# A change to a kernel

A Trainium2 kernel in raw Bass. Each change is traced through the code before it is run; then its result is given, and at the end why.

## The inputs

From the reference program:

~~~python
D_MODEL = 1024
BATCH = 1
SEQ = 512
DEPTH = 2
HEAD_DIM = 64
NSA_HEADS = 8
NSA_KV_HEADS = 2
NSA_GROUP = NSA_HEADS // NSA_KV_HEADS
SB_HEADS = 8
CMP_BLOCK = 32
CMP_STRIDE = 16
SLC_BLOCK = 64
SLC_TOPK = 16
WINDOW = 512
WIN_QBLOCK = 128
SLC_QCHUNK = 64
SB_QBLOCK = 128
D_FF = 2816
CONV_WIDTH = 3
ROPE_THETA = 10000.0
RMS_EPS = 1e-6
NEG_INF = -1e30
FORCE_BONUS = 1e4
NSA_WIDTH = NSA_HEADS * HEAD_DIM
KV_WIDTH = NSA_KV_HEADS * HEAD_DIM
SB_WIDTH = SB_HEADS * HEAD_DIM
IN_SPLITS = (NSA_WIDTH, 6 * KV_WIDTH, 3 * NSA_HEADS, 3 * SB_WIDTH, 2 * D_MODEL)
IN_WIDTH = sum(IN_SPLITS)
DEPTH_2 = 1
NA_HEADS = 8
NA_WIDTH = NA_HEADS * HEAD_DIM
NA_ROWS = 8
NA_COLS = 16
GRID_W = 64
DIL_PAIRS = ((128, 1), (512, 4), (2048, 16))
NB_GROUPS = len(DIL_PAIRS)
NB_HEADS_PER_GROUP = 4
NB_HEADS = NB_GROUPS * NB_HEADS_PER_GROUP
NB_WIDTH = NB_HEADS * HEAD_DIM
ALIBI_MAX_EXP = 8.0
LOCAL_QBLOCK = 64
N_IN = 3 * NA_WIDTH + 3 * NB_WIDTH + 2 * D_MODEL
NORM_EPS = 1e-6
def setup_inputs(seed=0):
    out = dict(first_inputs(seed))
    for name, value in second_inputs(seed + 1).items():
        if name != "x":
            out[name + "_2"] = value
    return out
def setup_inputs(seed=0):
    import zlib
    import numpy as np
    out = dict(_drawn_inputs(seed))
    spreads = {}
    factors = {'ck_pe': 28.492,
     'ck_b1': 48.519,
     'cv_pe': 4.859,
     'cv_b1': 7.888,
     'conv_b': 4.051,
     'g_post_ffn': 3.237,
     'ffn1_pre_g_2': 3.345,
     'ffn1_post_g_2': 4.931,
     'na_rpb_2': 2.773,
     'mix_post_g_2': 2.782,
     'ffn2_pre_g_2': 3.945,
     'ffn2_post_g_2': 5.8}
    for name, (base, spread) in spreads.items():
        noise = np.random.default_rng([zlib.crc32(name.encode()), seed]).standard_normal(out[name].shape)
        drawn = base * np.exp(spread * noise) if base else spread * noise
        out[name] = jnp.asarray(drawn.astype(out[name].dtype))
    for name, factor in factors.items():
        out[name] = (out[name] * factor).astype(out[name].dtype)
    return out
~~~

## The kernel

This version passes the check below. Parts that the changes do not touch are left out, as marked.

~~~python
import concourse.bass as bass
from concourse import mybir
from contextlib import ExitStack
import numpy as np
P = 128
T = 512
D = 1024
KT = D // P
TT = T // P
HD = 64
FF = 2816
FT = FF // P
# ... lines 13 to 52 left out
        to, (at, n) = (c, CONST_COLS[name]) if name in CONST_COLS else (c2, CONST2_COLS[name])
# ... lines 54 to 83 left out
def build(nc, A, consts, consts2, toep, out):
# ... lines 85 to 89 left out
    with ctx:
        def sem(name):
            return ctx.enter_context(nc.semaphore(name))
        def keep(name, shape, dt=f32):
            return ctx.enter_context(nc.sbuf_tensor(name, shape, dt))
# ... lines 95 to 100 left out
        negones = keep("negones", [P, P])
# ... lines 102 to 115 left out
        ident = C("ident")
        class Region:
            def __enter__(self):
                self.stack = ExitStack()
                self.stack.__enter__()
                return self
            def get(self, name, shape, dt=f32):
                return self.stack.enter_context(nc.sbuf_tensor(name, shape, dt))
            def __exit__(self, *a):
                self.stack.__exit__(*a)
        with Region() as r:
            branch = r.get("branch", [P, KT, T])
        hh = keep("hh", [P, KT, T], f32r)
        hl = keep("hl", [P, KT, T], f32r)
        with Region() as r:
            cosT = r.get("cosT", [P, T])
            sinT = r.get("sinT", [P, T])
            convc = r.get("convc", [P, CONVN])
            peT = r.get("peT", [P, DEPTH * 2, CMPL])
            cb1 = r.get("cb1", [P, DEPTH])
            with Region() as q:
                a1hi = q.get("a1hi", [P, FT, T], f32r)
                a1lo = q.get("a1lo", [P, FT, T], f32r)
            with Region() as q:
                posi = q.get("posi", [P, T], i32)
                ang = q.get("ang", [P, T])
                trn = q.get("trn", [P, T])
                trr = q.get("trr", [P, T])
                crows = q.get("crows", [88, 4, P])
                perows = q.get("perows", [CMPL, DEPTH * 2, P])
                xin = q.get("xin", [P, TT, D])
                grows = q.get("grows", [GAINS * KT, P])
            with Region() as q:
                onhi = q.get("onhi", [P, 4, T], f32r)
                onlo = q.get("onlo", [P, 4, T], f32r)
                with Region() as n:
                    nqT = n.get("nqT", [P, 4, T])
                    kT = n.get("kT", [P, 4, T])
                    kcT = n.get("kcT", [P, 2, NCMP])
                    vc = n.get("vc", [NCMP, 2, HD])
                    nv = n.get("nv", [P, TT, 4 * HD])
                    gate = n.get("gate", [P, TT, 24])
                    cs = n.get("cs", [P, 32, NCMP])
                    cstat = n.get("cstat", [P, 3, 32])
                    nstat = n.get("nstat", [P, 3, 64])
                    with Region() as m:
                        kvA = m.get("kvA", [P, 2, T])
                        kvB = m.get("kvB", [P, 2, T])
                        w1 = m.get("w1", [P, 2, CMPL, HD])
                        w2 = m.get("w2", [P, HD])
                        hid = m.get("hid", [P, 2 * NCMP])
# ... lines 167 to 172 stand in the diff
                oshi = q.get("oshi", [P, 4, T], f32r)
# ... lines 174 to 180 stand in the diff
                    ylo = n.get("ylo", [P, KT, T], f32r)
                    ga = n.get("ga", [P, T])
                    gb = n.get("gb", [P, T])
        with Region() as r:
            with Region() as q:
                a2hi = q.get("a2hi", [P, FT, T], f32r)
                a2lo = q.get("a2lo", [P, FT, T], f32r)
            with Region() as q:
                cst2 = q.get("cst2", [P, CONST2_N])
                tab = q.get("tab", [P, 8, 8, BAND])
                with Region() as n:
                    bqT = n.get("bqT", [P, 3, 2, T])
                    bkT = n.get("bkT", [P, 3, 2, T])
                    with Region() as m:
                        bv0 = m.get("bv0", [P, 7, 4 * HD])
                        bv = m.get("bv", [P, 2, TT, 4 * HD])
                obhi = q.get("obhi", [P, 6, T], f32r)
                oblo = q.get("oblo", [P, 6, T], f32r)
                with Region() as n:
                    aqT = n.get("aqT", [P, 4, T])
                    akT = n.get("akT", [P, 4, T])
                oahi = q.get("oahi", [P, 4, T], f32r)
                oalo = q.get("oalo", [P, 4, T], f32r)
                with Region() as n:
                    ob = n.get("ob", [P, 6, T])
                with Region() as n:
                    av = n.get("av", [P, 7, 8 * HD])
                    with Region() as m:
                        bstat = m.get("bstat", [P, 3, 48])
                        lse = m.get("lse", [P, 48])
                        with Region() as k:
                            dtab0 = k.get("dtab0", [P, 4, 3 * P])
                            dtab = k.get("dtab", [P, 8, P])
                            bP = k.get("bP", [P, 3, 2, WIN])
                            bPT = k.get("bPT", [P, 2, 2, WIN])
                        with Region() as k:
                            lseT = k.get("lseT", [4, 3, T])
                            alp = k.get("alp", [4, 3, T])
                            mz = k.get("mz", [4, 2, T])
                    with Region() as m:
                        avT = m.get("avT", [P, 4, T])
                        namask_bf = m.get("namask_bf", [P, 3, 32], bf16)
                        aP = m.get("aP", [P, 3, 2, WIN])
                        aPT = m.get("aPT", [P, 2, 2, WIN])
                        astat = m.get("astat", [P, 3, 32])
                with Region() as n:
                    y2hi = n.get("y2hi", [P, KT, T], f32r)
                    y2lo = n.get("y2lo", [P, KT, T], f32r)
                    ga2 = n.get("ga2", [P, T])
                    gb2 = n.get("gb2", [P, T])
        with Region() as r:
            ostage = r.get("ostage", [P, TT, D])
        def C2(name):
            at, n = CONST2_COLS[name]
            return cst2[:, at:at + n]
        pair = [ctx.enter_context(nc.psum_tensor(f"pair{i}", [P, 2, 512], f32)) for i in range(4)]
        bank = [pair[i // 2][:, i % 2, :] for i in range(8)]
        RSTD = bank[4]
        SQUARES = bank[5]
        NORM = [bank[6], bank[7]]
        YSUM = bank[6]
        w_loaded = [sem("w_loaded0"), sem("w_loaded1")]
        hi_ready = sem("hi_ready")
        lo_ready = sem("lo_ready")
        tile_done = sem("tile_done")
        dve_read = sem("dve_read")
        SEMS = {}
        for name in """const_in const2_in start_in table_in pos_in gains_in zeros_set toep_zero toep_filled
            start_x gains_t gains_set tables_t tables_copied ang_ready sin_done tables_ready negones_set
            x_ready sq_done sq_used sum_done rstd_done h_set hh_ready h_ready
            rs_ready rope_done k_exchanged cmp_in kvAB_ready v_ready v_ready_dve gateT_set gate_t gate_ready
            cmp_hid cmp_act cmp_out cmp_ready cs_done cs_masked cs_exp cs_probs
            nsa_scores nsa_max nsa_exp nsa_scaled nsa_transposed nsa_copied nsa_pv nsa_ohi nsa_ofree
            sqk_act sqk_dve z_done l_done L_ready Ls_ready arg_done w_ready spv_done so_hi so_lo
            gates_set y_set y2_hi y_ready
            aff_done conv_done gelu_done act_mul act_hi_done act_ready
            aqk_act aqk_dve av_turned av_act av_dve tab_in namask_set na_scores na_biased na_exp na_scaled na_transposed na_copied na_pv na_ohi na_ofree
            bqk_act bqk_dve dtab_set dil_scores dil_biased dil_exp dil_scaled dil_transposed dil_copied dil_pv ob_copied ln_done lse_ready lseT_done lseT_ready mx_ready aexp_done
            alpha_ready alpha_b alpha_used ob_hi ob_ready out_t out_ca out_cd out_st""".split():
            SEMS[name] = sem(name)
        S = type("Named", (), SEMS)
        NSA = [step for t in range(4) for step in [(t, None, None)] + [(t, b, i) for b in range(2) for i in range(TT)]]
        NSA_SCORES = [k for k, step in enumerate(NSA) if step[1] is not None]
# ... lines 264 to 272 stand in the diff
        NA_UNITS = [(DEPTH * VL + u // 2, u % 2) for u in range(47, 53)]
        def dil_cols(k, g, t, tiles):
            by_head = bstat[:, k, 16 * g + 8 * t:16 * g + 8 * t + 8].rearrange("p (h i) -> p h i", i=TT)
            return by_head[:, :, tiles[0]:tiles[-1] + 1]
        block = ctx.enter_context(nc.Block())
        w_in, w_in2 = A["w_in"], A["w_in_2"]
        @block.sync
        def _(sp):
            def unit(v, s, parts):
                sp.wait_ge(lo_ready, 2 * v + s + 1)
                for dst, src in parts:
                    sp.dma_start(dst, src).then_inc(w_loaded[s], 16)
            def wide(W, c0, s):
                src = W.rearrange("(k p) c -> p k c", p=P)[:, :, bass.ds(c0, 256)]
                dst = raw[:, s, :].rearrange("p (k c) -> p k c", k=8)
                return [(dst[:, 0:4], src[:, 0:4]), (dst[:, 4:8], src[:, 4:8])]
            def twin(Wa, ca, Wb, cb, s):
                dst = raw[:, s, :].rearrange("p (k t c) -> p k t c", k=8, t=2)
                return [(dst[:, :, i], W.rearrange("(k p) c -> p k c", p=P)[:, :, bass.ds(c, P)])
                        for i, (W, c) in enumerate(((Wa, ca), (Wb, cb)))]
            def half_rows(W, m, half, s):
                src = W[half * FH * P:(half + 1) * FH * P, bass.ds(m * P, P)].rearrange("(k p) c -> p k c", p=P)
                dst = raw[:, s, 0:FH * P].rearrange("p (k c) -> p k c", k=FH)
                return [(dst[:, 0:6], src[:, 0:6]), (dst[:, 6:FH], src[:, 6:FH])]
            def gated(W, c0, Wp, kp, m, s):
                dst = raw[:, s, 0:(KT + kp) * P].rearrange("p (k c) -> p k c", k=KT + kp)
                return [(dst[:, 0:KT], W.rearrange("(k p) c -> p k c", p=P)[:, :, bass.ds(c0, P)]),
                        (dst[:, KT:KT + kp], Wp.rearrange("(k p) c -> p k c", p=P)[:, :, bass.ds(m * P, P)])]
            sp.dma_start(cst[:, :], consts).then_inc(S.const_in, 16)
            for i in range(TT):
                sp.dma_start(xin[:, i, :], A["x"][0, i * P:(i + 1) * P, :]).then_inc(S.start_in, 16)
            sp.dma_start(posi[:, :], A["positions"].broadcast_to([P, T])).then_inc(S.pos_in, 16)
            norms = [("g_pre_mix", 0), ("g_post_mix", 0), ("g_pre_ffn", 0), ("g_post_ffn", 0),
                     ("g_pre_mix", 1), ("g_post_mix", 1), ("g_pre_ffn", 1), ("g_post_ffn", 1),
                     ("ffn1_pre_g_2", 0), ("ffn1_post_g_2", 0), ("mix_pre_g_2", 0), ("mix_post_g_2", 0),
                     ("ffn2_pre_g_2", 0), ("ffn2_post_g_2", 0)]
            for n, (name, l) in enumerate(norms):
                sp.dma_start(grows[n * KT:(n + 1) * KT, :], A[name][l].rearrange("(k p) -> k p", p=P)).then_inc(S.gains_in, 16)
            with sp.Fori(0, DEPTH) as l:
                v0 = l * VL
                W = w_in[l]
                for i in range(2):
                    unit(v0, i, wide(W, 256 * i, i))
                unit(v0 + 1, 0, wide(W, 512, 0))
                unit(v0 + 1, 1, twin(W, 768, W, 1024, 1))
                unit(v0 + 2, 0, twin(W, 896, W, 1152, 0))
                sp.wait_ge(S.x_ready, KT * (2 * l + 1))
                sp.wait_ge(S.tables_ready, 1)
                for kv, name in enumerate(("ck", "cv")):
                    for d in range(2):
                        sp.dma_start(w1[d * HD:(d + 1) * HD, kv], A[name + "_w1"][l].rearrange("(p d) h -> d p h", d=HD)).then_inc(S.cmp_in, 16)
# ... lines 324 to 394 left out
        def _(act):
# ... lines 396 to 484 left out
            with act.Fori(0, DEPTH) as l:
# ... lines 486 to 533 left out
                act.wait_ge(S.cmp_out, l + 1)
                act.activation(kcT[:, 0], bank[4][:, 0:NCMP], ACT.Copy)
                for g in range(2):
                    act.activation(kcT[(1 - g) * HD:(2 - g) * HD, 1], bank[4][g * HD:(g + 1) * HD, 0:NCMP], ACT.Copy)
                act.activation(vc[:, :, :], bank[4][0:NCMP, 64:192].rearrange("p (a c) -> p a c", a=2), ACT.Copy).then_inc(S.cmp_ready, 1)
                sb_qk(1, 1)
                for s in range(2):
                    tile(v0 + 5, s, 0)
                    act.activation(sv[:, 0:2, s * 256:(s + 1) * 256], bank[2 * s][:, :].rearrange("p (i c) -> p i c", i=2), ACT.Copy).then_inc(S.sqk_act, 1)
                    upper(v0 + 6, s)
                    if s == 0:
                        act.wait_ge(S.cs_masked, l + 1)
                        act.activation(cs[:, :, :], cs[:, :, :], ACT.Exp).then_inc(S.cs_exp, 1)
                def nsa_exp(a):
                    i = NSA[NSA_SCORES[a]][2]
                    w = (i + 1) * P
                    act.wait_ge(S.nsa_max, NA_ * l + a + 1)
                    if a >= 3:
                        act.wait_ge(S.nsa_transposed, NK * l + NSA_SCORES[a - 3] + 1)
                    for hf in range(2):
                        o = act.activation(nP[:, a % 3, hf, 0:w], pair[a % 2][:, hf, 0:w], ACT.Exp,
                                           bias=nstat[:, 0, 2 * a + hf:2 * a + hf + 1], accum_out=nstat[:, 1, 2 * a + hf:2 * a + hf + 1])
                    o.then_inc(S.nsa_exp, 1)
                def nsa_copy(k):
                    w = (NSA[k][2] + 1) * P
                    act.wait_ge(S.nsa_transposed, NK * l + k + 1)
                    if k >= 2:
                        act.wait_ge(S.nsa_pv, NK * l + k - 1)
                    act.activation(nPT[:, k % 2, :, 0:w], pair[2][:, :, 0:w], ACT.Copy).then_inc(S.nsa_copied, 1)
                def nsa_upper(t):
                    act.wait_ge(S.nsa_pv, NK * l + 9 * t + 9)
                    act.activation(onhi[:, t], bank[6 + t % 2][:, :], ACT.Copy).then_inc(S.nsa_ohi, 1)
                nsa_exp(0)
                for k in range(NK):
                    if k in NSA_AT:
                        if NSA_AT[k] + 1 < NA_:
                            nsa_exp(NSA_AT[k] + 1)
                        nsa_copy(k)
                    if k % 9 == 2 and k > 9:
                        nsa_upper(k // 9 - 1)
                nsa_upper(3)
                act.preload_act_table_set("natural_log_exp_and_others")
                def sb_softplus(n):
                    w = sb_step(n)[2]
                    e = sE[n % 2][:, :, 0:w]
                    act.wait_ge(S.z_done, SBN * l + n + 1)
                    if n >= 2:
                        act.wait_ge(S.L_ready, SBN * l + n - 1)
                    act.activation(e, pair[n % 3][:, :, 0:w], ACT.Abs)
                    act.drain()
                    act.activation(e, e, ACT.Exp, scale=-1.0)
# ... lines 585 to 591 stand in the diff
                    if n + 1 < SBN:
                        sb_softplus(n + 1)
                    w = sb_step(n)[2]
                    act.wait_ge(S.arg_done, SBN * l + n + 1)
# ... lines 596 to 603 stand in the diff
                out_proj(v0 + 14, 0, 4 * l + 1)
                pre_norm(4 * l + 2, 2 * l + 1)
                with act.Fori(0, FH) as i:
                    for s in range(2):
                        v = v0 + 16 + i
                        f = 2 * i + s
                        for mt, dst in ((0, tg), (1, tu)):
                            tile(v, s, mt)
                            if mt == 1:
                                upper(v + 1, s)
                            act.wait_ge(S.act_ready, FT * l + f + 1)
                            at = 176 * l + f + FT * mt
                            act.activation(dst[:, 0], bank[2 * s + mt][:, :], ACT.Identity,
                                           bias=convc[:, bass.ds(at + 132, 1)], scale=convc[:, bass.ds(at + 88, 1)]).then_inc(S.aff_done, 1)
                        act.wait_ge(S.conv_done, 2 * FT * l + 2 * f + 1)
                        act.activation(tg[:, 1], tg[:, 0], ACT.Gelu_apprx_tanh).then_inc(S.gelu_done, 1)
                        act.wait_ge(S.act_mul, FT * l + f + 1)
                        act.activation(a1hi[:, bass.ds(f, 1)].rearrange("p o t -> p (o t)"), tu[:, 1], ACT.Copy).then_inc(S.act_hi_done, 1)
                down(v0 + 27, 0, 4 * l + 3)
                pre_norm(4 * l + 4, 2 * l + 2)
            act.wait_ge(S.toep_zero, 16)
            act.dma_start(bass.AP(tensor=toep.tensor, offset=1, ap=[[TOEP, 120], [BAND + 1, 16], [1, 31]]),
                          bass.AP(tensor=A["na_rpb_2"].tensor, offset=0, ap=[[31, 120], [0, 16], [1, 31]])).then_inc(S.toep_filled, 16)
            v2 = DEPTH * VL
            zero = lambda c: 0
            def ffn2(u0, n, m, f0):
                if n > 4 * DEPTH:
                    pre_norm(n, m)
                with act.Fori(0, FH) as i:
                    for q in range(2):
                        v, s = v2 + i + (u0 + q) // 2, (u0 + q) % 2
                        f = f0 + 2 * i + q
                        tile(v, s, 0)
                        act.wait_ge(S.act_ready, f + 1)
                        act.activation(tg[:, 0], bank[2 * s][:, :], ACT.Silu).then_inc(S.gelu_done, 1)
                        upper(v + 1, s)
                        act.wait_ge(S.act_mul, f + 1)
                        act.activation(a2hi[:, bass.ds(2 * i + q, 1)].rearrange("p o t -> p (o t)"), tu[:, 1], ACT.Copy).then_inc(S.act_hi_done, 1)
            ffn2(0, 8, 4, DEPTH * FT)
            down(v2 + 11, 0, 9)
            pre_norm(10, 5)
            def dil_exp(a):
                g, t, i, tiles = DIL[a]
                n = WIN // len(tiles) if g else WIN
                act.wait_ge(S.dil_biased, a + 1)
                for hf in range(2):
                    for m, i in enumerate(tiles):
                        col = 16 * g + 4 * (2 * t + hf) + i
                        pr = bP[:, a % 3, hf, m * P:m * P + n]
                        o = act.activation(pr, pr, ACT.Exp, scale=-1.0, bias=bstat[:, 0, col:col + 1], accum_out=bstat[:, 1, col:col + 1])
                o.then_inc(S.dil_exp, 1)
# ... lines 655 to 690 left out
            for a in range(ND):
# ... lines 692 to 694 left out
                if a - 1 in DIL_END:
                    back_in_order(DIL_END.index(a - 1))
# ... lines 697 to 788 left out
        def _(dve):
# ... lines 790 to 806 left out
            def add_square(n, k, slot, first):
# ... lines 808 to 810 left out
                else:
                    dve.tensor_tensor(acc[:, :], acc[:, :], sq[:, slot], ALU.add).then_inc(S.sq_used, 1)
            def post_norm(n, scale):
                dve.drain()
                dve.wait_ge(S.rstd_done, n + 1)
                for k0 in range(0, KT, 2):
# ... lines 817 to 820 left out
                    for k in (k0, k0 + 1):
                        dve.scalar_tensor_tensor(x[:, k], NORM[k % 2][:, :], scale, x[:, k], ALU.mult, ALU.add).then_inc(S.x_ready, 1)
                    dve.drain()
            def down(v, s0, n):
                with dve.Fori(0, KT // 2) as i:
                    for q in range(2):
# ... lines 827 to 832 left out
                        dve.tensor_tensor(acc[:, :], acc[:, :], sq[:, q], ALU.add).then_inc(S.sq_used, 1)
# ... lines 834 to 844 left out
            def merged(v, s, yn, hi, lo, gab):
# ... lines 846 to 850 left out
                dve.tensor_tensor(YSUM[:, :], tmp[:, 0], tmp[:, 1], ALU.add).then_inc(S.y_set, 1)
# ... lines 852 to 859 left out
            dve.memset(negones[:, :], -1.0).then_inc(S.negones_set, 1)
# ... lines 861 to 874 left out
            def reduced(dst, turn, add):
                dve.tensor_scalar(trn[:, :], ang[:, :], 1.0 / TWO_PI, turn, ALU.mult, ALU.add)
                dve.drain()
                dve.tensor_scalar(trn[:, :], trn[:, :], ROUND, None, ALU.add)
# ... lines 879 to 881 left out
                for part in TURN_PARTS:
                    dve.drain()
                    dve.scalar_tensor_tensor(dst[:, :], trn[:, :], -part, src[:, :], ALU.mult, ALU.add)
                    src = dst
                dve.drain()
                if add:
                    dve.tensor_scalar(dst[:, :], dst[:, :], add, None, ALU.add)
# ... lines 889 to 897 left out
            with dve.Fori(0, DEPTH) as l:
# ... lines 899 to 901 left out
                def roped(v, s, mt, scale, out, last_read):
# ... lines 903 to 910 left out
                    dve.tensor_tensor(out, tmp[:, 0], tmp[:, 1], ALU.add).then_inc(S.rope_done, 1)
# ... lines 912 to 918 left out
                def with_pe(dst, src, kv, first):
                    pe_row = peT[:, bass.ds(2 * l + kv, 1), first:first + 16].broadcast_to([P, CMPL, 16])
                    return dve.tensor_tensor(dst.rearrange("p (n c) -> p n c", c=16), src.rearrange("p (n c) -> p n c", c=16), pe_row, ALU.add)
# ... lines 922 to 948 left out
                for b in range(2):
                    dve.tensor_tensor(cs[:, :].rearrange("p (t g i) c -> p g t i c", g=2, i=TT)[:, b],
                                      bank[4 + b][:, :].rearrange("p (h i c) -> p h i c", h=4, i=TT)[:, :, :, 0:NCMP], madd, ALU.add)
# ... lines 952 to 960 left out
                dve.tensor_reduce(cstat[:, 1], cs[:, :, :], AX.X, ALU.add)
                dve.drain()
                dve.reciprocal(cstat[:, 2], cstat[:, 1])
                dve.tensor_tensor(cs[:, :, :].rearrange("p (h i) c -> p h i c", i=TT), cs[:, :, :].rearrange("p (h i) c -> p h i c", i=TT), mmul, ALU.mult)
                dve.drain()
                dve.wait_ge(S.gate_ready, l + 1)
                dve.tensor_tensor(cstat[:, 2].rearrange("p (h i) -> p h i", i=TT), cstat[:, 2].rearrange("p (h i) -> p h i", i=TT),
                                  gate[:, :, :].rearrange("p i (h b) -> p h i b", b=3)[:, :, :, 0], ALU.mult)
                dve.drain()
                dve.tensor_tensor(cs[:, :, :], cs[:, :, :], over(2), ALU.mult)
                dve.drain().then_inc(S.cs_probs, 1)
                sb_v(1)
                def nsa_max(a):
                    w = (NSA[NSA_SCORES[a]][2] + 1) * P
                    dve.wait_ge(S.nsa_scores, NA_ * l + a + 1)
                    dve.tensor_reduce(nstat[:, 0, 2 * a:2 * a + 2], pair[a % 2][:, :, 0:w], AX.X, ALU.max, negate=True).then_inc(S.nsa_max, 1)
                def nsa_scale(a):
                    t, b, i = NSA[NSA_SCORES[a]]
                    w = (i + 1) * P
                    dve.wait_ge(S.nsa_exp, NA_ * l + a + 1)
                    dve.reciprocal(nstat[:, 2, 2 * a:2 * a + 2], nstat[:, 1, 2 * a:2 * a + 2])
                    dve.drain()
                    for hf in range(2):
                        pr = nP[:, a % 3, hf, 0:w]
                        g0 = 3 * (2 * t + hf) + 1 + b
                        o = dve.tensor_scalar(pr, pr, nstat[:, 2, 2 * a + hf:2 * a + hf + 1], gate[:, i, g0:g0 + 1], ALU.mult, ALU.mult)
                    o.then_inc(S.nsa_scaled, 1)
                def cmp_copy(k):
                    dve.wait_ge(S.nsa_transposed, NK * l + k + 1)
                    if k >= 2:
                        dve.wait_ge(S.nsa_pv, NK * l + k - 1)
                    dve.tensor_copy(nPT[0:NCMP, k % 2, :, :], pair[2][0:NCMP, :, :]).then_inc(S.nsa_copied, 1)
                def nsa_lower(t):
                    dve.wait_ge(S.nsa_ohi, 4 * l + t + 1)
                    dve.tensor_tensor(onlo[:, t], bank[6 + t % 2][:, :], onhi[:, t].bitcast(f32), ALU.subtract).then_inc(S.nsa_ofree, 1)
                nsa_max(0)
                nsa_max(1)
                for k in range(NK):
                    if k in NSA_AT:
                        nsa_scale(NSA_AT[k])
                        if NSA_AT[k] + 2 < NA_:
                            nsa_max(NSA_AT[k] + 2)
                    else:
                        cmp_copy(k)
                    if k % 9 == 3 and k > 9:
                        nsa_lower(k // 9 - 1)
                nsa_lower(3)
                def sb_sums(n):
                    t, j, w = sb_step(n)
                    dve.drain()
# ... lines 1011 to 1031 stand in the diff
                           ylo[:, bass.ds(m, 1)].rearrange("p o t -> p (o t)"), (ga, gb))
                dve.wait_ge(S.toep_zero, 16)
                out_proj(v0 + 14, 0, 4 * l + 1)
                post_norm(4 * l + 1, 1.0)
                pre_norm(4 * l + 2, 2 * l + 1)
                with dve.Fori(0, FH) as i:
                    for s in range(2):
                        v = v0 + 16 + i
                        f = 2 * i + s
                        for mt, dst in ((0, tg), (1, tu)):
                            tile(v, s, mt)
                            at = 176 * l + f + FT * mt
                            dve.wait_ge(S.aff_done, 2 * FT * l + 2 * f + mt + 1)
                            ps = bank[2 * s + mt]
                            dve.scalar_tensor_tensor(dst[:, 0, 1:T], ps[:, 0:T - 1], convc[:, bass.ds(at + 44, 1)], dst[:, 0, 1:T], ALU.mult, ALU.add)
                            dve.drain()
                            o = dve.scalar_tensor_tensor(dst[:, 0, 2:T], ps[:, 0:T - 2], convc[:, bass.ds(at, 1)], dst[:, 0, 2:T], ALU.mult, ALU.add)
                            o.then_inc(S.conv_done, 1)
                        dve.drain().then_inc(dve_read, 1)
                        dve.wait_ge(S.gelu_done, FT * l + f + 1)
                        dve.tensor_tensor(tu[:, 1], tg[:, 1], tu[:, 0], ALU.mult).then_inc(S.act_mul, 1)
                        dve.wait_ge(S.act_hi_done, FT * l + f + 1)
                        dve.tensor_tensor(a1lo[:, bass.ds(f, 1)].rearrange("p o t -> p (o t)"), tu[:, 1],
                                          a1hi[:, bass.ds(f, 1)].rearrange("p o t -> p (o t)").bitcast(f32), ALU.subtract).then_inc(S.act_ready, 1)
                dve.memset(acc[:, :], 0.0)
                down(v0 + 27, 0, 4 * l + 3)
                post_norm(4 * l + 3, 1.0)
                pre_norm(4 * l + 4, 2 * l + 2)
            v2 = DEPTH * VL
            zero = lambda c: 0
            def ffn2(u0, n, m, f0):
                if n > 4 * DEPTH:
                    pre_norm(n, m)
                with dve.Fori(0, FH) as i:
                    for q in range(2):
                        v, s = v2 + i + (u0 + q) // 2, (u0 + q) % 2
                        f = f0 + 2 * i + q
                        tile(v, s, 1)
                        dve.wait_ge(S.gelu_done, f + 1)
                        dve.tensor_tensor(tu[:, 1], bank[2 * s + 1][:, :], tg[:, 0], ALU.mult).then_inc(S.act_mul, 1)
                        dve.drain().then_inc(dve_read, 1)
                        dve.wait_ge(S.act_hi_done, f + 1)
                        dve.tensor_tensor(a2lo[:, bass.ds(2 * i + q, 1)].rearrange("p o t -> p (o t)"), tu[:, 1],
                                          a2hi[:, bass.ds(2 * i + q, 1)].rearrange("p o t -> p (o t)").bitcast(f32), ALU.subtract).then_inc(S.act_ready, 1)
                dve.memset(acc[:, :], 0.0)
            ffn2(0, 8, 4, DEPTH * FT)
            down(v2 + 11, 0, 9)
            post_norm(9, 0.5)
            pre_norm(10, 5)
            def dil_bias(a):
                g, t, i, tiles = DIL[a]
# ... lines 1083 to 1086 left out
                for hf in range(2):
                    for m, i in enumerate(tiles):
# ... lines 1089 to 1092 left out
                        o = dve.tensor_tensor_reduce(bP[:, a % 3, hf, m * P:m * P + n], pair[(a + 1) % 2][:, hf, m * P:m * P + n], far,
                                                     -1.0, 3e38, ALU.add, ALU.min, bstat[:, 0, col:col + 1])
# ... lines 1095 to 1134 left out
            def na_bias(a):
# ... lines 1136 to 1140 left out
                for hf in range(2):
                    o = dve.tensor_tensor_reduce(aP[:, a % 3, hf].rearrange("p (c r) -> p c r", r=8), pair[(a + 1) % 2][:, hf, 0:WIN].rearrange("p (c r) -> p c r", r=8),
                                                 tab[:, 2 * t + hf, :, off:off + 32].rearrange("p r c -> p c r"), -1.0, 3e38, ALU.add, ALU.min, astat[:, 0, 2 * a + hf:2 * a + hf + 1])
# ... lines 1144 to 1147 left out
            for u, (v, s) in enumerate(NA_UNITS):
# ... lines 1149 to 1176 left out
                if u == 1:
                    dve.wait_ge(S.aexp_done, 1)
                    dve.tensor_tensor(mz[:, 1], alp[:, 0], alp[:, 1], ALU.add)
                    dve.drain()
                    dve.tensor_tensor(mz[:, 1], mz[:, 1], alp[:, 2], ALU.add)
# ... lines 1182 to 1225 left out
        def _(pe):
# ... lines 1227 to 1280 left out
            def variance(n):
                pe.wait_ge(S.sq_used, KT * n + KT)
                pe.matmul(SQUARES[:, :], negones[:, :], acc[:, :], start=True, stop=True).then_inc(S.sum_done, 2)
            def variance_of_x(n):
                for k in range(KT):
                    pe.wait_ge(S.sq_done, KT * n + k + 1)
                    pe.matmul(SQUARES[:, :], negones[:, :], sq[:, k % 2], start=k == 0, stop=k == KT - 1).then_inc(S.sq_used, 1)
# ... lines 1288 to 1325 left out
            with pe.Fori(0, DEPTH) as l:
# ... lines 1327 to 1378 left out
                def nsa_score(a):
# ... lines 1380 to 1383 left out
                    for hf in range(2):
                        rows = slice(hf * HD, (hf + 1) * HD)
                        pe.matmul(pair[a % 2][:, hf, 0:w], nqT[rows, t, i * P:(i + 1) * P],
                                  kT[rows, b + (2 if hf != t // 2 else 0), 0:w], start=True, stop=False)
                    for hf in range(2):
                        o = pe.matmul(pair[a % 2][:, hf, i * P:w], ident_bf[:, :], causal_bf[:, :], start=False, stop=True)
                    o.then_inc(S.nsa_scores, 1)
                def nsa_transpose(k):
# ... lines 1392 to 1394 left out
                    if b is None:
                        pe.wait_ge(S.cs_probs, l + 1)
                        for hf in range(2):
                            for i in range(TT):
                                o = pe.transpose(pair[2][0:NCMP, hf, i * P:(i + 1) * P], cs[:, (2 * t + hf) * TT + i, :], ident)
                    else:
                        a = NSA_AT[k]
                        pe.wait_ge(S.nsa_scaled, NA_ * l + a + 1)
                        for hf in range(2):
                            for j in range(i + 1):
                                o = pe.transpose(pair[2][:, hf, j * P:(j + 1) * P], nP[:, a % 3, hf, j * P:(j + 1) * P], ident)
                    o.then_inc(S.nsa_transposed, 1)
                def nsa_values(k):
                    t, b, i = NSA[k]
                    pe.wait_ge(S.nsa_copied, NK * l + k + 1)
                    ob_ = bank[6 + t % 2]
                    if b is None:
                        if t >= 2:
                            pe.wait_ge(S.nsa_ofree, 4 * l + t - 1)
                        for hf in range(2):
                            o = pe.matmul(ob_[hf * HD:(hf + 1) * HD, :], vc[:, t // 2, :], nPT[0:NCMP, k % 2, hf, :], start=True, stop=False)
                    else:
                        at = b * 2 * HD + (t // 2) * HD
                        for j in range(i + 1):
                            for hf in range(2):
                                o = pe.matmul(ob_[hf * HD:(hf + 1) * HD, i * P:(i + 1) * P], nv[:, j, at:at + HD],
                                              nPT[:, k % 2, hf, j * P:(j + 1) * P], start=False, stop=b == 1 and i == TT - 1 and j == i)
                    o.then_inc(S.nsa_pv, 1)
                pe.wait_ge(S.sqk_act, 6 * l + 5)
                pe.wait_ge(S.sqk_dve, 6 * l + 5)
                nsa_score(0)
                pe.wait_ge(S.sqk_act, 6 * l + 6)
                pe.wait_ge(S.sqk_dve, 6 * l + 6)
                nsa_score(1)
                pe.wait_ge(S.v_ready, l + 1)
                pe.wait_ge(S.v_ready_dve, l + 1)
                for k in range(-1, NK):
                    if k + 1 in NSA_AT and NSA_AT[k + 1] + 2 < NA_:
                        nsa_score(NSA_AT[k + 1] + 2)
                    if k + 1 < NK:
                        nsa_transpose(k + 1)
                    if k >= 0:
                        nsa_values(k)
                def z_scores(n):
                    t, j, w = sb_step(n)
                    if n >= 3:
                        pe.wait_ge(S.w_ready, SBN * l + n - 2)
                    for hf in range(2):
                        rows = slice(hf * HD, (hf + 1) * HD)
                        pe.matmul(pair[n % 3][:, hf, 0:w], skT[rows, t, j * P:(j + 1) * P], sqT[rows, t, j * P:T], start=True, stop=False)
                    for hf in range(2):
                        o = pe.matmul(pair[n % 3][:, hf, 0:P], ident_bf[:, :], strict_bf[:, :], start=False, stop=True)
                    o.then_inc(S.z_done, 1)
                def z_minus_sums(n):
# ... lines 1449 to 1457 stand in the diff
                def sb_values(n):
                    t, j, w = sb_step(n)
                    ob_ = bank[6 + t % 2]
                    if j == TT - 1:
                        if t >= 2:
                            pe.wait_ge(S.so_lo, 4 * l + t - 1)
                        else:
                            pe.wait_ge(S.nsa_ofree, 4 * l + 3 + t)
                        add_zeros(6 + t % 2, True)
                    pe.wait_ge(S.w_ready, SBN * l + n + 1)
                    for hf in range(2):
                        h = 2 * t + hf
                        o = pe.matmul(ob_[hf * HD:(hf + 1) * HD, j * P:T], sv[:, j, h * HD:(h + 1) * HD], sW[:, n % 3, hf, 0:w], start=False, stop=j == 0)
                    o.then_inc(S.spv_done, 1)
                pe.wait_ge(S.nsa_exp, NA_ * (l + 1))
                z_scores(0)
                z_scores(1)
                pe.wait_ge(S.nsa_copied, NK * (l + 1))
                z_scores(2)
                for n in range(SBN):
                    z_minus_sums(n)
                    if n >= 1:
                        sb_values(n - 1)
                        if n + 2 < SBN:
                            z_scores(n + 2)
                sb_values(SBN - 1)
                with pe.Fori(0, KT) as m:
                    pe.wait_ge(S.w_ready, SBN * (l + 1))
                    gated(v0 + 6 + m, 0, (onhi, onlo), 4)
                    pe.wait_ge(S.so_lo, 4 * l + 4)
                    gated(v0 + 6 + m, 1, (oshi, oslo), 4)
                for i in range(4):
                    two_tiles(v0 + 14 + i // 2, i % 2, (yhi, ylo), (lambda k: pe.wait_ge(S.y_ready, 8 * l + k + 1)) if i == 0 else None)
                variance(4 * l + 1)
                variance_of_x(4 * l + 2)
                with pe.Fori(0, FH) as i:
                    for s in range(2):
                        two_tiles(v0 + 16 + i, s, H, h_tiles(2 * l + 1) if s == 0 else None)
                down(v0 + 27, 0, a1hi, a1lo, FT * (l + 1))
                variance(4 * l + 3)
                variance_of_x(4 * l + 4)
            v2 = DEPTH * VL
            zero = lambda c: 0
            def ffn2_up(u0, n, m):
                if n > 4 * DEPTH:
                    variance_of_x(n)
                with pe.Fori(0, FH) as i:
                    for q in range(2):
                        two_tiles(v2 + i + (u0 + q) // 2, (u0 + q) % 2, H, h_tiles(m) if q == 0 else None)
            ffn2_up(0, 8, 4)
            down(v2 + 11, 0, a2hi, a2lo, FT * (DEPTH + 1))
# ... lines 1509 to 1517 left out
            def dil_score(a):
# ... lines 1519 to 1521 left out
                for m, i in enumerate(tiles):
                    k0, n = (BAND_KEY[i], WIN) if g == 0 else (P * i, P)
                    for hf in range(2):
                        rows = slice(hf * HD, (hf + 1) * HD)
                        o = pe.matmul(pair[(a + 1) % 2][:, hf, m * P:m * P + n], bqT[rows, g, t, i * P:(i + 1) * P], bkT[rows, g, t, k0:k0 + n], start=True, stop=True)
# ... lines 1527 to 1578 left out
            def na_score(a):
# ... lines 1580 to 1582 left out
                for hf in range(2):
                    rows = slice(hf * HD, (hf + 1) * HD)
                    pe.matmul(pair[(a + 1) % 2][:, hf, 0:WIN], aqT[rows, t, i * P:(i + 1) * P], akT[rows, t, 8 * NA_COL[i]:8 * NA_COL[i] + WIN], start=True, stop=False)
                for hf in range(2):
                    mask = namask_bf[:, NA_KIND[i]].rearrange("p (c o) -> p c o", o=1).broadcast_to([P, 32, 8])
                    o = pe.matmul(pair[(a + 1) % 2][:, hf, 0:WIN].rearrange("p (c r) -> p c r", r=8), ident_bf[:, :], mask, start=False, stop=True)
# ... lines 1589 to 1711 left out
~~~

## The check

Each version is built for the chip and then run in the instruction-level simulator with its race detector on. The run must end, and the outputs must be finite and agree with the reference within bounds. A version can fail by a data race, a semaphore race, a deadlock, NaN or inf, wrong values, a read of memory that it has not written, or a refusal by the build. The simulator fills memory that was never written with NaN and refuses most reads of bytes that still belong to an earlier tile.

## Change 1, to the kernel above

~~~diff
--- before.py
+++ after.py
@@ -167,6 +167,7 @@
                     with Region() as m:
                         nP = m.get("nP", [P, 3, 2, T])
                         nPT = m.get("nPT", [P, 2, 2, T])
+                        m.get("sv_room", [P, T])
                         sv = m.get("sv", [P, TT, 8 * HD])
                         skT = m.get("skT", [P, 4, T])
                         sqT = m.get("sqT", [P, 4, T])
@@ -174,7 +175,7 @@
                 oslo = q.get("oslo", [P, 4, T], f32r)
                 with Region() as n:
                     sL = n.get("sL", [P, 2, 2, T])
-                    sLs = n.get("sLs", [P, 3, 2, 3 * P])
+                    sLs = n.get("sLs", [P, 4, 2, 3 * P])
                     sW = n.get("sW", [P, 3, 2, T])
                 with Region() as n:
                     yhi = n.get("yhi", [P, KT, T], f32r)
@@ -264,9 +265,16 @@
         NSA_AT = {k: a for a, k in enumerate(NSA_SCORES)}
         NK, NA_ = len(NSA), len(NSA_SCORES)
         SBN = 4 * TT
+        SB = [(0, 3), (0, 2), (0, 1), (1, 3), (0, 0), (1, 2), (1, 1), (2, 3), (1, 0), (2, 2), (2, 1), (3, 3), (2, 0), (3, 2), (3, 1), (3, 0)]
+        SB_END = [SB.index((t, 0)) for t in range(4)]
         def sb_step(n):
-            j = TT - 1 - n % TT
-            return n // TT, j, T - j * P
+            t, j = SB[n]
+            return t, j, T - j * P
+        def sb_before(n):
+            t, j = SB[n]
+            return SB.index((t, j + 1))
+        def sb_sums_until(n):
+            return sum(j > 0 for t, j in SB[:n + 1])
         DIL = [(0, t, i, (i,)) for t in range(2) for i in range(TT)] + [(g, t, 2 * u, (2 * u, 2 * u + 1)) for g in (1, 2) for t in range(2) for u in range(2)]
         ND, DIL_END = len(DIL), (4, 8, 10, 12, 14, 16)
         DIL_UNITS = [(DEPTH * VL + u // 2, u % 2) for u in range(38, 47)]
@@ -585,7 +593,7 @@
                     act.drain()
                     act.activation(e, e, ACT.Ln, bias=1.0).then_inc(S.l_done, 1)
                 def sb_upper(t):
-                    act.wait_ge(S.spv_done, SBN * l + TT * t + TT)
+                    act.wait_ge(S.spv_done, SBN * l + SB_END[t] + 1)
                     act.activation(oshi[:, t], bank[6 + t % 2][:, :], ACT.Copy).then_inc(S.so_hi, 1)
                 sb_softplus(0)
                 for n in range(SBN):
@@ -596,8 +604,8 @@
                     if n >= 3:
                         act.wait_ge(S.spv_done, SBN * l + n - 2)
                     act.activation(sW[:, n % 3, :, 0:w], pair[n % 3][:, :, 0:w], ACT.Exp).then_inc(S.w_ready, 1)
-                    if n % TT == 2 and n > TT:
-                        sb_upper(n // TT - 1)
+                    if n - 2 in SB_END:
+                        sb_upper(SB_END.index(n - 2))
                 sb_upper(3)
                 with act.Fori(0, KT) as m:
                     merge(v0 + 6 + m, 0, yhi[:, bass.ds(m, 1)].rearrange("p o t -> p (o t)"), (ga, gb), 8 * l + m)
@@ -1011,21 +1019,21 @@
                     dve.wait_ge(S.l_done, SBN * l + n + 1)
                     if n >= 2:
                         dve.wait_ge(S.arg_done, SBN * l + n - 1)
-                    L, Ls = sL[:, n % 2], sLs[:, n % 3]
+                    L, Ls = sL[:, n % 2], sLs[:, n % 4]
                     dve.scalar_tensor_tensor(L[:, :, 0:w], pair[n % 3][:, :, 0:w], 0.0, sE[n % 2][:, :, 0:w], ALU.max, ALU.add).then_inc(S.L_ready, 1)
                     if j > 0:
                         dve.drain()
                         o = dve.tensor_copy(Ls[:, :, 0:P], L[:, :, 0:P])
                         if j < TT - 1:
-                            o = dve.tensor_tensor(Ls[:, :, P:w], L[:, :, P:w], sLs[:, (n - 1) % 3, :, 0:w - P], ALU.add)
+                            o = dve.tensor_tensor(Ls[:, :, P:w], L[:, :, P:w], sLs[:, sb_before(n) % 4, :, 0:w - P], ALU.add)
                         o.then_inc(S.Ls_ready, 1)
                 def sb_lower(t):
                     dve.wait_ge(S.so_hi, 4 * l + t + 1)
                     dve.tensor_tensor(oslo[:, t], bank[6 + t % 2][:, :], oshi[:, t].bitcast(f32), ALU.subtract).then_inc(S.so_lo, 1)
                 for n in range(SBN):
                     sb_sums(n)
-                    if n % TT == 3 and n > TT:
-                        sb_lower(n // TT - 1)
+                    if n - 3 in SB_END:
+                        sb_lower(SB_END.index(n - 3))
                 sb_lower(3)
                 with dve.Fori(0, KT) as m:
                     merged(v0 + 6 + m, 0, 8 * l + m, yhi[:, bass.ds(m, 1)].rearrange("p o t -> p (o t)"),
@@ -1449,9 +1457,9 @@
                     t, j, w = sb_step(n)
                     pe.wait_ge(S.L_ready, SBN * l + n + 1)
                     if j < TT - 1:
-                        pe.wait_ge(S.Ls_ready, (TT - 1) * 4 * l + (TT - 1) * t + TT - 1 - j)
+                        pe.wait_ge(S.Ls_ready, (TT - 1) * 4 * l + sb_sums_until(sb_before(n)))
                         for hf in range(2):
-                            pe.matmul(pair[n % 3][:, hf, P:w], negones[:, :], sLs[:, (n - 1) % 3, hf, 0:w - P], start=False, stop=True, skip_group_check=True)
+                            pe.matmul(pair[n % 3][:, hf, P:w], negones[:, :], sLs[:, sb_before(n) % 4, hf, 0:w - P], start=False, stop=True, skip_group_check=True)
                     for hf in range(2):
                         o = pe.matmul(pair[n % 3][:, hf, 0:w], C("negtri"), sL[:, n % 2, hf, 0:w], start=False, stop=True, skip_group_check=True)
                     o.then_inc(S.arg_done, 1)
~~~

### Trace

1. The diff, hunk by hunk.
- An unnamed `sv_room` [P, T] is placed between `nPT` and `sv`; `sv`, `skT` and `sqT` move up by 2048 bytes per partition.
- `sLs` goes from 3 to 4 slots, adding 3072 bytes; `sW`, above it, moves up.
- `SB` lists the 16 steps in a new order. `SB_END`, `sb_before` and `sb_sums_until` are new, and `sb_step` reads `SB`.
- ACT: `sb_upper` waits on `S.spv_done` by `SB_END`, and its place follows `n - 2 in SB_END`.
- DVE: `sLs` is indexed `n % 4` and `sb_before(n) % 4`; `sb_lower` is placed by `n - 3 in SB_END`.
- PE: the `S.Ls_ready` target and the `sLs` slot follow `sb_before`.

2. Steps by number: 0 (0,3), 1 (0,2), 2 (0,1), 3 (1,3), 4 (0,0), 5 (1,2), 6 (1,1), 7 (2,3), 8 (1,0), 9 (2,2), 10 (2,1), 11 (3,3), 12 (2,0), 13 (3,2), 14 (3,1), 15 (3,0). All 16 pairs occur once, and j falls within each t. `SB_END` = [4, 8, 12, 15]. `sb_before` is called only for j < 3: 1→0, 2→1, 4→2, 5→3, 6→5, 8→6, 9→7, 10→9, 12→10, 13→11, 14→13, 15→14.

3. Do the widths match? Step 5 has w = 256 and reads `0:w - P` = 128 columns of step 3, whose w is 128. Step 6 has 384 and reads 256 of step 5. Step 8 has 512 and reads 384 of step 6, the full slot. Only written columns are read.

4. Is a slot overwritten before its last reader? Writers are steps with j > 0: slot 0 by 0; slot 1 by 1, 5, 9, 13; slot 2 by 2, 6, 10, 14; slot 3 by 3, 7, 11. DVE at step n has waited for `arg_done` ≥ 16l + n - 1, so PE steps through n - 2 have finished.
- Step 5 over step 1: last PE reader 2, covered through 3.
- Step 6 over step 2: reader 4, covered through 4, exactly enough.
- Step 7 over 3: reader 5, covered through 5.
- Step 9 over 5: reader 6, covered through 7.
- Step 10 over 6: reader 8, covered through 8. Step 11 over 7: reader 9, covered through 9.
- Step 13 over 9: reader 10. Step 14 over 10: reader 12, covered through 12.
DVE's own reads never share the slot being written: step 5 reads 3 and writes 1, step 9 reads 3 and writes 1, step 14 reads 1 and writes 2. The `dve.drain()` opening `sb_sums` orders its read after the earlier write. With three slots step 5 would have read and written differently; with four every reuse is covered.

5. `Ls_ready` counts. Twelve steps have j > 0, matching `(TT - 1) * 4 * l`. For step 4 the target is the count through step 2, 3. For step 5 it is 4. For step 8, through 6, it is 6 (0, 1, 2, 3, 5, 6). For step 15, through 14, it is 12. DVE is the only incrementer and goes in n order, so no other increment can meet a wait early.

6. Do interleaved heads clash in PSUM? t even uses bank 6, t odd bank 7. The values order is 0, 1, 2 (bank 6), 3 (bank 7), 4 (6), 5, 6 (7), 7 (6, t = 2). `add_zeros` fires at j = 3. Its body is left out, but its bank argument at step 3 is 7 while bank 6 is still accumulating; the Trainium skill says a first matmul clears bits only in the bank it writes. At step 3 the wait is `nsa_ofree` ≥ 4l + 4, which is `nsa_lower(3)`, the last reader of bank 7. At step 7 PE waits `so_lo` ≥ 4l + 1, DVE's read of bank 6 for t = 0; at step 11 ≥ 4l + 2 for bank 7. So t = 2 and t = 3 reuse is closed.

7. Could those waits form a cycle? `sb_values(4)` comes in PE's trip 5. ACT's `sb_upper(0)` comes in trip 6 after `arg_done` 7 and waits `spv_done` 5. DVE's `sb_lower(0)` comes after `sb_sums(7)`, which needs `l_done` 8 from `sb_softplus(7)`, issued earlier in ACT's trip 6. PE needs `so_lo` 1 in trip 8, after `z_minus_sums(8)`, whose `L_ready` 9 is behind `sb_lower(0)`. ACT's trip 6 needs only `z_minus_sums(6)`, which needs `sb_sums(6)`. No cycle.
For t = 1: upper in trip 10, lower after 11, needed by PE in trip 12. For t = 2: upper in trip 14 with `spv_done` 13 from PE trip 13, lower after 15. t = 3 follows the loops. `so_hi` and `so_lo` therefore advance in t order.

8. The other rotations, `pair[n % 3]`, `sL[:, n % 2]`, `sE` and `sW[:, n % 3]`, go by n, as do their waits (`w_ready` n - 2, `arg_done` n - 1, `L_ready` n - 1, `spv_done` n - 2). Reordering pairs changes none of these.

9. Does the larger `sLs` run `sW` into live `sv`? Offsets are taken from the end of `onlo`, with NCMP = 31 (the 32/16 windows over 512). First region: `nqT` 8192, `kT` 16384, `kcT` 16632, `vc` 17144, `nv` 21240, `gate` 21624, `cs` 25592, `cstat` 25976, `nstat` 26744, `nP` 39032, `nPT` 47224, `sv_room` 49272. Second region: `oshi`, `oslo` 16384, `sL` 24576, `sLs` 36864, `sW` 49152. `sv` begins at 49272, leaving 120 bytes. Padding in the first column would only push `sv` higher. Before the change `sW` ended at 46080 against 47224.

10. New overlaps. `sLs` and `sW` lie over `nP` and `nPT`. `sL` and `sLs` writes follow `z_done`, and `z_scores(0)` is issued after every `nsa_values`; the Trainium skill says matmuls complete in program order. `sW` follows `arg_done`, later still. `sv` at 49272 to 57464 overlies the end of `w1`, `w2` and `hid` (which end at 51824); the old range 47224 to 55416 also held them. The printed ACT write to `sv` follows `cmp_out`; DVE's is left out. `skT` starts at 57464, above them. `ga` and `gb` (49152 to 53248) overlie `sv`, but their merge uses tiles from `gated`, after `sb_values(15)` on PE.

11. Space. `sqT` now ends at 73848, plus 16384 for `onhi` and `onlo` is 90232; `a1hi` and `a1lo` reach 90112 from the same base. The peak of this region grows by 120 bytes, padding aside. The full total includes left-out `keep` lines and cannot be formed.

12. Weighing: among the tightest accesses are step 6 over step 2's slot, closed by `dve.wait_ge(S.arg_done, SBN * l + n - 1)`, and `sW` below `sv`, closed by `sv_room` with 120 bytes spare. No printed line leaves a fault. The remaining risk is the unseen space total. The forecast is that it passes.

Verdict before the run: it passes the check (chance of passing: 90 in 100).

### Result

The version passed the check. It also gave the right result on a Trainium2 chip.

## Why change 1 passed

A near version read memory that it had not written, or went out of bounds:

~~~text
RuntimeError: Attempt to read data for sbuf tensor sv (id: 58) accessed memory that's potentially conflicting with
  - sW (line 123, 
~~~

From that version to this one:

~~~diff
--- before.py
+++ after.py
@@ -168,4 +168,5 @@
                         nP = m.get("nP", [P, 3, 2, T])
                         nPT = m.get("nPT", [P, 2, 2, T])
+                        m.get("sv_room", [P, T])
                         sv = m.get("sv", [P, TT, 8 * HD])
                         skT = m.get("skT", [P, 4, T])
~~~

The riskiest place is the boundary between `sW` and `sv`. `sLs` goes from three slots to four, adding 3072 bytes, which lifts the end of `sW` from 46080 to 49152 bytes. `sv` is still read by `sb_values` while `sW` is written, so the two may not share bytes.

Summing the printed shapes, with 31 compressed blocks and no padding, `nPT` ends at 47224. In the near version `sv` would start there, and the last 1928 bytes of `sW` would lie on its first 2048 bytes, `sv[:, 0]`. Slot 2 of `sW` holds steps with `n % 3 == 2`; its second half runs from 47104 to 49152. The ACT write of step 2, three blocks wide, already reaches 48640, inside `sv[:, 0]`.

The message names this pair: a read of `sv` conflicting with `sW`. Which read fired is not shown. The only line that differs is `m.get("sv_room", [P, T])`. Its 2048 bytes move `sv` to 49272, 120 bytes above `sW`. In the kernel before the change the three-slot `sLs` protected it, with 1144 bytes to spare.

The rule, that the simulator refuses most reads of bytes that still belong to another tensor, comes from the check and the message; the offsets come from the code. This version also ran correctly on the chip.

The trace in hindsight. The forecast was right. Step 9 decided it: `sW` to 49152, `sv` from 49272, 120 bytes apart; recounting gives the same sums. Step 4 closed the other risk, reuse of the four `sLs` slots.

Step 7 is false in "ACT's trip 6 needs only `z_minus_sums(6)`". With l = 0 that trip also needs `z_done` 8 and `L_ready` 6 for `sb_softplus(7)`, and `spv_done` 4 and 5. All come from earlier trips, so the absence of a cycle stands.

Steps 6 and 10 rested partly on left-out lines, `add_zeros` and the DVE write to `sv`; step 11 left the space total open. The pass settles all three for the check.

To carry over. When a buffer in one scope is enlarged, add up in bytes where its neighbours end against tensors of an overlapping scope that are still read, as with `sW` under `sv`; a placeholder that nothing reads may be what keeps them apart.
